# A change to a kernel

A Trainium2 kernel in raw Bass. Each change is traced through the code before it is run; then its result is given, and at the end why.

## The inputs

From the reference program:

~~~python
D_MODEL = 1024
BATCH = 1
SEQ = 2048
DEPTH = 1
MIX_WIDTH = D_MODEL
RG_WIDTH = MIX_WIDTH // 2
RG_BLOCKS = 8
RG_BLOCK = RG_WIDTH // RG_BLOCKS
CONV_WIDTH = 4
C_RG = 8.0
GLA_HEADS = 4
GLA_VAL = MIX_WIDTH - RG_WIDTH
GLA_KEY = GLA_VAL // 2
GLA_DK = GLA_KEY // GLA_HEADS
GLA_DV = GLA_VAL // GLA_HEADS
GATE_RANK = 16
GATE_NORM = 16.0
CHUNK = 64
IN_WIDTH = 2 * RG_WIDTH + 2 * GLA_KEY + 2 * GLA_VAL + GATE_RANK
N_GROUPS = 4
EXPERTS_PER_GROUP = 8
N_EXPERTS = N_GROUPS * EXPERTS_PER_GROUP
TOP_K = 2
D_EXPERT = D_MODEL
EXPERT_BLOCK = 128
EPS = 1e-6
kernel_name = "hymba_rglru_gla_hmoe_layer"
_drawn_inputs = setup_inputs
def setup_inputs(seed: int = 0) -> dict:
    key = jax.random.key(seed)
    ks = jax.random.split(key, 24)
    f32 = jnp.float32
    nrm = lambda k, shape, scale: jax.random.normal(k, shape, f32) * scale
    u = jax.random.uniform(ks[9], (DEPTH, RG_WIDTH), f32, minval=0.9, maxval=0.999)
    a0 = u ** (1.0 / C_RG)
    rg_lambda = jnp.log(a0) - jnp.log1p(-a0)
    return {
        "x": jax.random.normal(ks[0], (BATCH, SEQ, D_MODEL), f32),
        "norm_mix": 1.0 + nrm(ks[1], (DEPTH, D_MODEL), 0.02),
        "w_in": nrm(ks[2], (DEPTH, D_MODEL, IN_WIDTH), D_MODEL ** -0.5),
        "conv_w": nrm(ks[3], (DEPTH, CONV_WIDTH, RG_WIDTH), CONV_WIDTH ** -0.5),
        "conv_b": nrm(ks[4], (DEPTH, RG_WIDTH), 0.01),
        "w_rg_a": nrm(ks[5], (DEPTH, RG_BLOCKS, RG_BLOCK, RG_BLOCK), RG_BLOCK ** -0.5),
        "b_rg_a": nrm(ks[6], (DEPTH, RG_BLOCKS, RG_BLOCK), 0.01),
        "w_rg_x": nrm(ks[7], (DEPTH, RG_BLOCKS, RG_BLOCK, RG_BLOCK), RG_BLOCK ** -0.5),
        "b_rg_x": nrm(ks[8], (DEPTH, RG_BLOCKS, RG_BLOCK), 0.01),
        "rg_lambda": rg_lambda,
        "rg_norm": 1.0 + nrm(ks[10], (DEPTH, RG_WIDTH), 0.02),
        "w_alpha_up": nrm(ks[11], (DEPTH, GATE_RANK, GLA_KEY), GATE_RANK ** -0.5),
        "b_alpha": nrm(ks[12], (DEPTH, GLA_KEY), 0.01),
        "gla_norm": 1.0 + nrm(ks[13], (DEPTH, GLA_DV), 0.02),
        "w_out": nrm(ks[14], (DEPTH, MIX_WIDTH, D_MODEL), MIX_WIDTH ** -0.5),
        "norm_ffn": 1.0 + nrm(ks[15], (DEPTH, D_MODEL), 0.02),
        "w_router_group": nrm(ks[16], (DEPTH, D_MODEL, N_GROUPS), D_MODEL ** -0.5),
        "b_router_group": nrm(ks[17], (DEPTH, N_GROUPS), 0.01),
        "w_router_expert": nrm(ks[18], (DEPTH, D_MODEL, N_EXPERTS), D_MODEL ** -0.5),
        "b_router_expert": nrm(ks[19], (DEPTH, N_EXPERTS), 0.01),
        "w_exp_gate": nrm(ks[20], (DEPTH, N_EXPERTS, D_MODEL, D_EXPERT), D_MODEL ** -0.5),
        "w_exp_up": nrm(ks[21], (DEPTH, N_EXPERTS, D_MODEL, D_EXPERT), D_MODEL ** -0.5),
        "w_exp_down": nrm(ks[22], (DEPTH, N_EXPERTS, D_EXPERT, D_MODEL), D_EXPERT ** -0.5),
        "norm_final": 1.0 + nrm(ks[23], (D_MODEL,), 0.02),
    }
def setup_inputs(seed=0):
    import zlib
    import numpy as np
    out = dict(_drawn_inputs(seed))
    spreads = {}
    factors = {'b_rg_a': 33.571,
     'b_rg_x': 30.403,
     'b_alpha': 8.0,
     'gla_norm': 3.811,
     'b_router_group': 21.077,
     'b_router_expert': 12.573,
     'norm_final': 8.463,
     'rg_norm': 4.533,
     'norm_ffn': 3.444}
    for name, (base, spread) in spreads.items():
        noise = np.random.default_rng([zlib.crc32(name.encode()), seed]).standard_normal(out[name].shape)
        drawn = base * np.exp(spread * noise) if base else spread * noise
        out[name] = __import__('jax').numpy.asarray(drawn.astype(out[name].dtype))
    for name, factor in factors.items():
        out[name] = (out[name] * factor).astype(out[name].dtype)
    return out
~~~

## The kernel

This version passes the check below. Parts that the changes do not touch are left out, as marked.

~~~python
from contextlib import ExitStack
import concourse.bass as bass
from concourse import mybir
F32 = mybir.dt.float32
F32R = mybir.dt.float32r
I32 = mybir.dt.int32
U32 = mybir.dt.uint32
ALU = mybir.AluOpType
ACT = mybir.ActivationFunctionType
AX = mybir.AxisListType.X
P = 128
D = 1024
SEQ = 2048
KT = D // P
RG = 512
CT = RG // P
CONV = 4
HEADS = 4
DK = 64
DV = 128
HP = HEADS * DK // P
RANK = 16
CHUNK = 64
GT = 512
GROUPS = SEQ // GT
TT = GT // P
TILES = SEQ // P
NCH = GT // CHUNK
NG = 4
EPG = 8
NE = NG * EPG
NR = NG + NE
EPS = 1e-6
BLOCKS = (SEQ * 2 + NE * (P - 1) + P - 1) // P
SLOTS = (BLOCKS + 1) * P
GATE_NORM = 16.0
C_RG = 8.0
COL_X, COL_Y, COL_Q, COL_K, COL_V, COL_G, COL_A = 0, 512, 1024, 1280, 1536, 2048, 2560
IN_W = 2576
class Steps:
# ... lines 41 to 43 left out
        self.marks = {}
    def begin_loop(self, g):
        self.base, self.n, self.g = self.n, 0, g
        self.ahead, self.marks = self.marks, {}
    def tick(self, name=None):
        self.n += 1
        if name is not None:
            assert name not in self.marks, name
            self.marks[name] = self.n
        return self.sem, 1
# ... lines 54 to 57 left out
    def at(self, name, g):
        return self.sem, self.known.get("base", 0) + self.known.get("per", 1) * g + self.known.get(name, 1)
    def before(self, name):
        return self.sem, self.known.get("ahead", {}).get(name, 1)
    def table(self):
        return {**self.marks, "base": self.base, "per": self.n, "ahead": self.ahead}
RESULTS = ([(f"T{k}", "AV"[k % 2]) for k in range(KT)]
# ... lines 65 to 77 stand in the diff
def build(nc, T, known):
    tables = {}
    x_rows = T["x"].rearrange("b s d -> (b s) d")
    out_rows = T["out"].rearrange("b s d -> (b s) d")
    w_in = T["w_in"][0].rearrange("(k p) n -> p k n", p=P)
# ... lines 83 to 86 left out
    with ExitStack() as ctx:
# ... lines 88 to 92 left out
        ones = keep_sb("ones", [P, P])
        logits = keep_sb("logits", [P, TILES, NR])
# ... lines 95 to 102 left out
def mixer(nc, T, known, tables, x_rows, w_in, h_dram, hn_dram, ident, ones, logits, sem):
    with ExitStack() as ctx:
        def sb(name, shape, dt=F32):
            return ctx.enter_context(nc.sbuf_tensor(name, shape, dt))
        def ps(name, shape, dt=F32):
            return ctx.enter_context(nc.psum_tensor(name, shape, dt))
        wout = sb("wout", [P, KT, D])
        wal = sb("wal", [P, KT, RANK])
        wup = sb("wup", [RANK, HP * P])
# ... lines 112 to 118 left out
        lam = sb("lam", [P, CT])
        sp = sb("sp", [P, 4, CT])
# ... lines 121 to 123 left out
        rbias = sb("rbias", [P, NR])
        keepm = sb("keepm", [P, HEADS * P], U32)
        restart = sb("restart", [P, GT])
        ring = sb("ring", [P, 4, KT, P])
        wvg = sb("wvg", [P, KT, RG])
        xs = sb("xs", [P, TT, D])
        hnT = sb("hnT", [P, KT, GT])
        xr = sb("xr", [P, CT, GT + CONV - 1])
        xc = sb("xc", [P, CT, GT])
        yr = sb("yr", [P, CT, GT])
        rg_tmp = sb("rg_tmp", [P, 5, GT])
        rt, it, at_, th, uu = (rg_tmp[:, i] for i in range(5))
        junk = rg_tmp[:, 0:2].rearrange("p a b -> p (a b)")
        hcar = sb("hcar", [P, CT])
# ... lines 138 to 146 stand in the diff
        vt = sb("vt", [P, TT, RG])
        sg = sb("sg", [P, TT, RG])
# ... lines 149 to 156 stand in the diff
        attp = [ps(f"attp{i}", [P, HEADS * P]) for i in range(2)]
        kvp = ps("kvp", [P, 2, HP, DV])
        op = ps("op", [P, HEADS * DV])
        consts_in = sem("m_consts_in")
# ... lines 161 to 164 left out
        wvg_in = sem("m_wvg_in")
# ... lines 166 to 171 left out
        group_done = sem("m_group_done")
# ... lines 173 to 175 left out
        passed_v = sem("m_passed_v")
        S = {k: Steps(sem(f"m_steps_{k}"), known.get(k, {})) for k in "PAV"}
        PE_, A_, V_ = S["P"], S["A"], S["V"]
# ... lines 179 to 184 left out
        N_CONST = 15 + CONV + 4
        @block.sync
        def _(sync):
            def ring_load(i):
                c = tile_cols[i % 12]
                sync.dma_start(ring[:, i % 4], w_in[:, :, c:c + P]).then_inc(wring_in[i % 4], 16)
# ... lines 191 to 199 stand in the diff
            const(wup[:], T["w_alpha_up"][0])
            const(cb[:], T["conv_b"][0].rearrange("(c p) -> p c", p=P))
            const(gb[:, 0], T["b_rg_a"][0].rearrange("(c b) i -> (b i) c", b=2))
# ... lines 203 to 208 left out
            const(wrt[:, :, NG:NR], T["w_router_expert"][0].rearrange("(k p) n -> p k n", p=P))
            const(rbias[:, 0:NG], T["b_router_group"].partition_broadcast(P))
            const(rbias[:, NG:NR], T["b_router_expert"].partition_broadcast(P))
# ... lines 212 to 217 stand in the diff
                    src = T[w][0].rearrange("(c b) i j -> b i c j", b=2)[b]
                    const(bd[b * 64:(b + 1) * 64, i, :, b * 64:(b + 1) * 64], src)
            sync.dma_start(wout[:], T["w_out"][0].rearrange("(k p) n -> p k n", p=P)).then_inc(wout_in, 16)
            with sync.Fori(0, GROUPS) as g:
                sync.wait_ge(*PE_.at("T7", g))
# ... lines 223 to 253 left out
        def _(pool):
# ... lines 255 to 270 left out
            for k in range(KT):
                s = rgn[:, k:k + 1] if k < CT else glan[:]
                nc.gpsimd.tensor_scalar(wout[:, k], wout[:, k], s, None, ALU.mult).then_inc(wout_scaled, 1)
        @block.scalar
        def _(act):
# ... lines 276 to 287 stand in the diff
                    if t:
                        act.wait_ge(hn_stat, (TT + 1) * n + t)
                    nc.scalar.activation(junk, xs[:, t], ACT.Square, accum_out=stat[:, t:t + 1]).then_inc(hn_stat, 1)
# ... lines 291 to 296 stand in the diff
                def empty(name, dst, **kw):
                    i = ORDER.index(name)
                    func = kw.pop("func", ACT.Copy)
                    act.wait_ge(*PE_.at(name, g))
                    own()
                    nc.scalar.activation(dst, kw.pop("src", big[i % 4][:]), func, **kw).then_inc(*A.tick(kw_name(name)))
# ... lines 303 to 308 left out
                empty("AL", alow, src=big[ORDER.index("AL") % 4][0:RANK, :])
                for t in range(TT):
                    empty(f"V{t}", vt[:, t])
# ... lines 312 to 320 stand in the diff
                    empty(f"GA{c}", rt, func=ACT.Sigmoid, bias=gb[:, 0, c:c + 1])
                    empty(f"GX{c}", it, func=ACT.Sigmoid, bias=gb[:, 1, c:c + 1])
                    own()
                    nc.scalar.activation(at_, rt, ACT.Exp, scale=sp[:, 0, c:c + 1]).then_inc(*A.tick())
                    nc.scalar.activation(th, rt, ACT.Tanh, scale=sp[:, 3, c:c + 1]).then_inc(*A.tick(f"th{c}"))
# ... lines 326 to 383 stand in the diff
        @block.vector
        def _(dve):
            V = V_
            def own():
                dve.wait_ge(*V.now())
# ... lines 389 to 392 left out
            nc.vector.memset(hcar[:], 0.0).then_inc(*V.tick())
            nc.vector.memset(att[:], 0.0).then_inc(*V.tick())
            nc.vector.memset(st[:], 0.0).then_inc(*V.tick("zeroed"))
            dve.wait_ge(consts_made, 8)
            nc.vector.tensor_copy(keepm[:], attmask).then_inc(*V.tick())
            dve.wait_ge(*A_.before("p2"))
            nc.vector.tensor_scalar(sp[:, 1], lam[:], -1.0, 0.0, ALU.mult, ALU.max).then_inc(*V.tick())
            own()
            nc.vector.tensor_tensor(sp[:, 1], sp[:, 1], sp[:, 2], ALU.add).then_inc(*V.tick())
            own()
            nc.vector.tensor_scalar(sp[:, 0], sp[:, 1], -C_RG, None, ALU.mult).then_inc(*V.tick())
            nc.vector.tensor_scalar(sp[:, 3], sp[:, 1], C_RG, None, ALU.mult).then_inc(*V.tick("sp"))
            def norm_rows(n):
                dve.wait_ge(hn_stat, (TT + 1) * n + TT)
                if not isinstance(n, int):
                    dve.wait_ge(hn_ready, TT * n)
                nc.vector.tensor_scalar(stat[:, 4:8], stat[:, 0:4], 1.0 / D, EPS, ALU.mult, ALU.add).then_inc(hn_rs, 1)
                dve.wait_ge(hn_stat, (TT + 1) * (n + 1))
                nc.vector.reciprocal(stat[:, 12:16], stat[:, 8:12]).then_inc(hn_rs, 1)
                dve.wait_ge(hn_rs, 2 * n + 2)
                for t in range(TT):
                    nc.vector.tensor_scalar(xs[:, t], xs[:, t], stat[:, 12 + t:13 + t], None, ALU.mult).then_inc(hn_ready, 1)
            norm_rows(0)
            dve.sem_inc(group_done, 1)
            with dve.Fori(0, GROUPS) as g:
                V.begin_loop(g)
                def result(name):
                    dve.wait_ge(*PE_.at(name, g))
                    own()
                    return big[ORDER.index(name) % 4]
                for k in range(1, KT, 2):
                    b = result(f"T{k}")
                    nc.vector.tensor_scalar(hnT[:, k], b[:], nmix[:, k:k + 1], None, ALU.mult).then_inc(*V.tick(f"e:T{k}"))
# ... lines 426 to 434 left out
                nc.vector.tensor_copy(xr[:, :, 0:CONV - 1], xr[:, :, GT:GT + CONV - 1]).then_inc(*V.tick("halo"))
                for c in range(HP):
                    b = result(f"L{c}")
                    dve.wait_ge(*A_.at(f"a:L{c}", g))
# ... lines 439 to 445 stand in the diff
                def rg(c):
                    dve.wait_ge(*A_.at(f"th{c}", g))
                    own()
                    nc.vector.tensor_scalar(uu, th, 1.0, None, ALU.add).then_inc(*V.tick())
# ... lines 450 to 454 left out
                    nc.vector.tensor_tensor(it, it, xc[:, c], ALU.mult).then_inc(*V.tick())
                    dve.wait_ge(*A_.at(f"sq{c}", g))
                    own()
                    nc.vector.tensor_tensor(uu, th, it, ALU.mult).then_inc(*V.tick())
                    own()
# ... lines 460 to 570 stand in the diff
        @block.tensor
        def _(pe):
            pe.wait_ge(consts_made, 8)
            pe.wait_ge(consts_in, 16 * N_CONST)
            with pe.Fori(0, GROUPS) as g:
                PE_.begin_loop(g)
                def bank(name):
                    i = ORDER.index(name)
                    if i >= 4:
                        E = A_ if EMPTIED_BY[ORDER[i - 4]] == "A" else V_
                        pe.wait_ge(*E.at("e:" + ORDER[i - 4], g))
                    return big[i % 4]
# ... lines 583 to 591 left out
                def channels(i):
                    n = tile_names[i]
                    b = bank(n)
                    pe.wait_ge(wring_in[i % 4], 48 * g + 16 * (i // 4 + 1))
                    for k in range(KT):
                        m = nc.tensor.matmul(b[:], ring[:, i % 4, k], hnT[:, k], start=(k == 0), stop=(k == KT - 1))
                    m.then_inc(*PE_.tick(n))
                def tokens(n, t):
                    b = bank(f"{n}{t}")
                    pe.wait_ge(wvg_in, 32 * g + (16 if n == "V" else 32))
                    for k in range(KT):
                        m = nc.tensor.matmul(b[:], hnT[:, k, t * P:(t + 1) * P], wvg[:, k], start=(k == 0), stop=(k == KT - 1))
                    m.then_inc(*PE_.tick(f"{n}{t}"))
                def gates(c):
                    for i, n in enumerate((f"GA{c}", f"GX{c}")):
# ... lines 607 to 637 stand in the diff
                        for c in range(HP):
                            tt = 2 * q + t
                            m = nc.tensor.transpose(b[:, (t * HP + c) * P:(t * HP + c + 1) * P],
                                                    qk[:, HP + c, tt * P:(tt + 1) * P], ident[:])
                    m.then_inc(*PE_.tick(f"KE{q}"))
# ... lines 643 to 646 left out
                def scores(t):
                    if t >= 2:
                        pe.wait_ge(*V_.at(f"keep{t-2}", g))
                    else:
                        pe.wait_ge(*V_.at("ks", g))
                    for i, h in enumerate(by_rows):
                        if i == HP:
                            m.then_inc(*PE_.tick())
                            rows_apart()
                        r, c = slice(DK * (h % 2), DK * (h % 2) + DK), h // 2
                        m = nc.tensor.matmul(attp[t % 2][:, h * P:(h + 1) * P], ks[r, c, t * P:(t + 1) * P],
                                             qk[r, c, t * P:(t + 1) * P], start=True, stop=True)
                    m.then_inc(*PE_.tick(f"att{t}"))
                def outer(t):
# ... lines 661 to 674 left out
                def attend(t):
# ... lines 676 to 678 left out
                    for h in range(HEADS):
                        cs = slice(h * DV, (h + 1) * DV)
                        m = nc.tensor.matmul(op[:, cs], att[:, t % 2, h * P:(h + 1) * P], vt[:, t, cs],
                                             start=(h == 0), stop=False, skip_group_check=True)
                    for ch in range(2):
# ... lines 684 to 688 left out
                        for i, h in enumerate(by_rows):
# ... lines 690 to 694 left out
                            m = nc.tensor.matmul(op[tk, h * DV:(h + 1) * DV], qk[r, c, t * P + CHUNK * ch:t * P + CHUNK * (ch + 1)],
                                                 st[r, j % 2, c], start=False, stop=(ch == 1), skip_group_check=True)
# ... lines 697 to 718 stand in the diff
                        m = nc.tensor.transpose(b[:, h * P:(h + 1) * P], ot[:, t, h * DV:(h + 1) * DV], ident[:])
                    m.then_inc(*PE_.tick(f"YT{t}"))
# ... lines 721 to 735 stand in the diff
                        pe.wait_ge(*V_.at(f"hn{t}", g))
                        for k in range(4):
                            kk = 4 * q + k
                            m = nc.tensor.transpose(b[:, k * P:(k + 1) * P], hn2[t % 2][:, kk * P:(kk + 1) * P], ident[:])
                        m.then_inc(*PE_.tick(f"H{t}{q}"))
                    b = bank(f"R{t}")
                    pe.wait_ge(*A_.at(f"e:H{t}0", g))
                    pe.wait_ge(*V_.at(f"e:H{t}1", g))
# ... lines 744 to 755 stand in the diff
        def sb(name, shape, dt=F32):
            return ctx.enter_context(nc.sbuf_tensor(name, shape, dt))
# ... lines 758 to 916 left out
def experts(nc, T, slot_dram, hn_dram, y_dram, ident, btab, sem):
    KU = 4
    UNITS = 12
    STAGE = 4
    UW = KU * 512
    with ExitStack() as ctx:
        def sb(name, shape, dt=F32):
            return ctx.enter_context(nc.sbuf_tensor(name, shape, dt))
# ... lines 925 to 942 left out
        w_in = [sem(f"e_w_in{u}") for u in range(UNITS)]
# ... lines 944 to 1080 left out
        def _(dve):
# ... lines 1082 to 1089 left out
            def h_half(n, b):
                dve.wait_ge(gelu_done, 2 * b + n + 1)
                hs = hb[:, n * 512:(n + 1) * 512]
# ... lines 1093 to 1189 left out
        def sb(name, shape, dt=F32):
            return ctx.enter_context(nc.sbuf_tensor(name, shape, dt))
# ... lines 1192 to 1252 left out
def kernel(**inputs):
# ... lines 1254 to 1258 left out
    for _ in range(2):
        nc = bacc.Bacc("TRN2", target_bir_lowering=False, num_devices=1)
        T = {n: nc.dram_tensor(f"in_{n}", a.shape, mybir.dt.from_np(a.dtype), kind="ExternalInput").ap()
             for n, a in arrays.items()}
        T["out"] = nc.dram_tensor("out_0", (1, SEQ, D), F32, kind="ExternalOutput").ap()
# ... lines 1264 to 1266 left out
~~~

## The check

Each version is built for the chip and then run in the instruction-level simulator with its race detector on. The run must end, and the outputs must be finite and agree with the reference within bounds. A version can fail by a data race, a semaphore race, a deadlock, NaN or inf, wrong values, a read of memory that it has not written, or a refusal by the build. The simulator fills memory that was never written with NaN and refuses most reads of bytes that still belong to an earlier tile.

## Change 1, to the kernel above

~~~diff
--- before.py
+++ after.py
@@ -65,13 +65,12 @@
            + [(f"X{c}", "A") for c in range(CT)] + [("AL", "A")]
            + [(f"V{t}", "A") for t in range(TT)] + [("L0", "V"), ("L1", "V")]
            + [("GA0", "A"), ("GX0", "A")] + [(n, "V") for n in ("Q0", "Q1", "K0", "K1")]
-           + [("GA1", "A"), ("GX1", "A")] + [(f"Y{c}", "A") for c in range(CT)]
-           + [("GA2", "A"), ("GX2", "A"), ("G0", "V"), ("G1", "V")]
-           + [("GA3", "A"), ("GX3", "A"), ("G2", "V"), ("G3", "V"), ("KE0", "V"), ("KE1", "V"), ("SS", "V")]
-           + [(f"YT{t}", "A") for t in range(TT)]
+           + [("GA1", "A"), ("GX1", "A"), ("Y0", "A"), ("Y1", "A"), ("KE0", "V"), ("KE1", "V")]
+           + [("GA2", "A"), ("GX2", "A"), ("Y2", "A"), ("Y3", "A"), ("GA3", "A"), ("GX3", "A")]
+           + [("G0", "V"), ("G1", "V"), ("YT0", "A"), ("G2", "V"), ("SS", "V"), ("YT1", "A"), ("G3", "V"), ("YT2", "A")]
            + [r for t in range(TT) for r in
-              ([(f"O{t}{n}{h}", "V") for n in range(2) for h in "rg"]
-               + ([(f"H{t-1}{q}", "AV"[q]) for q in range(2)] + [(f"R{t-1}", "V")] if t else []))]
+              ([(f"O{t}{n}", "V") for n in range(2)]
+               + ([(f"H{t-1}{q}", "AV"[q]) for q in range(2)] + [(f"R{t-1}", "V")] if t else [("YT3", "A")]))]
            + [(f"H{TT-1}{q}", "AV"[q]) for q in range(2)] + [(f"R{TT-1}", "V")])
 ORDER = [r for r, _ in RESULTS]
 EMPTIED_BY = dict(RESULTS)
@@ -138,9 +137,9 @@
         alow = uu[0:RANK]
         qk = sb("qk", [P, 4, GT])
         ks = sb("ks", [P, HP, GT])
-        z1 = sb("z1", [P, HP, GT])
+        z_all = sb("z_all", [P, 2 * HP, GT])
+        z1, z2 = z_all[:, 0:HP], z_all[:, HP:]
         attmask = z1[:, 0]
-        z2 = sb("z2", [P, HP, GT])
         bb = sb("bb", [P, HP, GT])
         dc = sb("dc", [P, HP, NCH])
         keT = sb("keT", [P, TT, HP * P])
@@ -149,8 +148,10 @@
         att = sb("att", [P, 2, HEADS * P])
         st = sb("st", [P, 2, HP, DV])
         ot = sb("ot", [P, TT, RG])
+        yT = z_all[:, 0:CT]
+        osq = sb("osq", [P, 2, DV])
         hres = [hnT[:, 6:8, :].rearrange("p a b -> p (a b)"), bb[:].rearrange("p a b -> p (a b)")]
-        stat = sb("stat", [P, 96])
+        stat = sb("stat", [P, 64])
         hn2 = [hnT[:, 2 + 2 * i:4 + 2 * i, :].rearrange("p a b -> p (a b)") for i in range(2)]
         hn2T = hnT[:, 0:2, :].rearrange("p a (b t) -> p (a b) t", t=P)
         big = [ps(f"big{i}", [P, 512]) for i in range(4)]
@@ -191,9 +192,6 @@
             def const(dst, src):
                 sync.dma_start(dst, src, allow_slow_non_contiguous=True).then_inc(consts_in, 16)
             sync.dma_start(xs[:], x_rows[0:GT].rearrange("(t p) d -> p t d", p=P)).then_inc(x_in, 16)
-            for i in range(4):
-                ring_load(i)
-            sync.dma_start(wvg[:], w_in[:, :, COL_V:COL_V + RG]).then_inc(wvg_in, 16)
             const(nmix[:], T["norm_mix"][0].rearrange("(k p) -> p k", p=P))
             const(nffn[:], T["norm_ffn"].partition_broadcast(P))
             const(wal[:], w_in[:, :, COL_A:COL_A + RANK])
@@ -212,6 +210,9 @@
             for j in range(CONV):
                 sync.dma_start(cw[:, :, j], T["conv_w"][0, j].rearrange("(c p) -> p c", p=P),
                                allow_slow_non_contiguous=True).then_inc(consts_in, 16)
+            for i in range(4):
+                ring_load(i)
+            sync.dma_start(wvg[:], w_in[:, :, COL_V:COL_V + RG]).then_inc(wvg_in, 16)
             sync.wait_ge(prep, 1)
             for i, w in enumerate(("w_rg_a", "w_rg_x")):
                 for b in range(2):
@@ -276,12 +277,13 @@
             A = A_
             def own():
                 act.wait_ge(*A.now())
-            act.wait_ge(consts_in, 16 * N_CONST)
-            nc.scalar.activation(sp[:, 0], lam[:], ACT.Abs).then_inc(*A.tick("p0"))
-            own()
-            nc.scalar.activation(sp[:, 1], sp[:, 0], ACT.Exp, scale=-1.0).then_inc(*A.tick("p1"))
-            own()
-            nc.scalar.activation(sp[:, 2], sp[:, 1], ACT.Ln, bias=1.0).then_inc(*A.tick("p2"))
+            def softplus():
+                act.wait_ge(consts_in, 16 * N_CONST)
+                nc.scalar.activation(sp[:, 0], lam[:], ACT.Abs).then_inc(*A.tick("p0"))
+                own()
+                nc.scalar.activation(sp[:, 1], sp[:, 0], ACT.Exp, scale=-1.0).then_inc(*A.tick("p1"))
+                own()
+                nc.scalar.activation(sp[:, 2], sp[:, 1], ACT.Ln, bias=1.0).then_inc(*A.tick("p2"))
             def norm_stats(n):
                 act.wait_ge(x_in, 16 * (n + 1))
                 for t in range(TT):
@@ -291,6 +293,7 @@
                 act.wait_ge(hn_rs, 2 * n + 1)
                 nc.scalar.activation(stat[:, 8:12], stat[:, 4:8], ACT.Sqrt).then_inc(hn_stat, 1)
             norm_stats(0)
+            softplus()
             act.wait_ge(*V_.before("sp"))
             with act.Fori(0, GROUPS) as g:
                 A.begin_loop(g)
@@ -312,9 +315,9 @@
                 for c in range(HP):
                     empty(f"L{c}", z1[:, c], func=ACT.Abs, bias=bal[:, c:c + 1])
                 own()
-                nc.scalar.activation(z1[:], z1[:], ACT.Exp, scale=-1.0).then_inc(*A.tick())
+                nc.scalar.activation(z1, z1, ACT.Exp, scale=-1.0).then_inc(*A.tick())
                 own()
-                nc.scalar.activation(z1[:], z1[:], ACT.Ln, bias=1.0).then_inc(*A.tick("ln"))
+                nc.scalar.activation(z1, z1, ACT.Ln, bias=1.0).then_inc(*A.tick("ln"))
                 def gates(c):
                     if c:
                         act.wait_ge(*V_.at(f"scan{c-1}", g))
@@ -326,58 +329,70 @@
                     act.wait_ge(*V_.at(f"oma{c}", g))
                     own()
                     nc.scalar.activation(th, th, ACT.Sqrt).then_inc(*A.tick(f"sq{c}"))
+                def attended(t):
+                    act.wait_ge(*PE_.at(f"o{t}", g))
+                    nc.scalar.activation(ot[:, t], op[:], ACT.Copy).then_inc(*A.tick(f"o{t}"))
+                    for h in range(HEADS):
+                        if h % 2 == 0:
+                            own()
+                        j = 32 + t * HEADS + h
+                        nc.scalar.activation(osq[:, h % 2], ot[:, t, h * DV:(h + 1) * DV],
+                                             ACT.Square, accum_out=stat[:, j:j + 1]).then_inc(*A.tick(f"os{t}" if h == HEADS - 1 else None))
+                def root(name, cols):
+                    act.wait_ge(*V_.at(name, g))
+                    own()
+                    nc.scalar.activation(cols, cols, ACT.Sqrt).then_inc(*A.tick("rt:" + name))
+                def silu(t):
+                    empty(f"G{t}", sg[:, t], func=ACT.Sigmoid)
+                def turned(t):
+                    empty(f"YT{t}", yT[:, :, t * P:(t + 1) * P], src=big[ORDER.index(f"YT{t}") % 4][:].rearrange("p (h t) -> p h t", h=HEADS))
                 gates(0)
                 act.wait_ge(*V_.at("b", g))
                 own()
-                nc.scalar.activation(z1[:], bb[:], ACT.Exp, scale=1.0 / GATE_NORM).then_inc(*A.tick("eb"))
-                nc.scalar.activation(z2[:], bb[:], ACT.Exp, scale=-1.0 / GATE_NORM).then_inc(*A.tick("enb"))
+                nc.scalar.activation(z1, bb[:], ACT.Exp, scale=1.0 / GATE_NORM).then_inc(*A.tick("eb"))
+                nc.scalar.activation(z2, bb[:], ACT.Exp, scale=-1.0 / GATE_NORM).then_inc(*A.tick("enb"))
                 last = bb[:].rearrange("p a (n c) -> p a n c", c=CHUNK)[:, :, :, CHUNK - 1]
                 nc.scalar.activation(dc[:], last, ACT.Exp, scale=1.0 / GATE_NORM).then_inc(*A.tick("dc"))
-                gates(1)
                 act.wait_ge(*V_.at("bend", g))
                 own()
-                nc.scalar.activation(z1[:], z1[:], ACT.Exp, scale=1.0 / GATE_NORM).then_inc(*A.tick("eend"))
-                for c in range(CT):
+                nc.scalar.activation(z1, z1, ACT.Exp, scale=1.0 / GATE_NORM).then_inc(*A.tick("eend"))
+                gates(1)
+                for c in range(2):
                     empty(f"Y{c}", yr[:, c], func=ACT.Gelu_apprx_tanh)
                 gates(2)
-                for t in range(2):
-                    empty(f"G{t}", sg[:, t], func=ACT.Sigmoid)
+                empty("Y2", yr[:, 2], func=ACT.Gelu_apprx_tanh)
+                attended(0)
+                empty("Y3", yr[:, 3], func=ACT.Gelu_apprx_tanh)
                 gates(3)
-                for t in range(2, TT):
-                    empty(f"G{t}", sg[:, t], func=ACT.Sigmoid)
-                act.wait_ge(*V_.at(f"scan{CT-1}", g))
-                norm_stats(g + 1)
+                silu(0)
+                root("oms0", stat[:, 48:52])
+                attended(1)
+                silu(1)
                 for c in range(CT):
                     act.wait_ge(*V_.at(f"y{c}", g))
                     own()
                     nc.scalar.activation(xc[:, c], yr[:, c], ACT.Square).then_inc(*A.tick(f"ysq{c}"))
-                for t in range(TT):
-                    act.wait_ge(*PE_.at(f"o{t}", g))
-                    nc.scalar.activation(ot[:, t], op[:], ACT.Copy).then_inc(*A.tick(f"o{t}"))
-                    own()
-                    for h in range(HEADS):
-                        j = 32 + t * HEADS + h
-                        nc.scalar.activation(junk[:, 0:DV] if h % 2 else junk[:, DV:2 * DV], ot[:, t, h * DV:(h + 1) * DV],
-                                             ACT.Square, accum_out=stat[:, j:j + 1]).then_inc(*A.tick(f"os{t}{h}"))
-                        own()
-                act.wait_ge(*V_.at("oms", g))
-                own()
-                nc.scalar.activation(stat[:, 64:84], stat[:, 64:84], ACT.Sqrt).then_inc(*A.tick("ort"))
-                for t in range(TT):
-                    empty(f"YT{t}", qk[:, :, t * P:(t + 1) * P], src=big[ORDER.index(f"YT{t}") % 4][:].rearrange("p (h t) -> p h t", h=HEADS))
+                turned(0)
+                silu(2)
+                root("oms1", stat[:, 52:56])
+                attended(2)
+                root("yms", uu)
+                turned(1)
+                silu(3)
+                root("oms2", stat[:, 56:60])
+                norm_stats(g + 1)
+                attended(3)
+                turned(2)
+                root("oms3", stat[:, 60:64])
+                turned(3)
                 for t in range(TT + 1):
+                    if t:
+                        empty(f"H{t-1}0", hn2T[:, 0:4], src=big[ORDER.index(f"H{t-1}0") % 4][:].rearrange("p (k t) -> p k t", k=4))
                     if t < TT:
                         act.wait_ge(*V_.at(f"h{t}", g))
                         own()
                         nc.scalar.activation(junk, hres[t % 2], ACT.Square, accum_out=stat[:, 16 + t:17 + t]).then_inc(*A.tick(f"hsq{t}"))
-                        act.wait_ge(*V_.at(f"hms{t}", g))
-                        own()
-                        nc.scalar.activation(stat[:, 20 + t:21 + t], stat[:, 20 + t:21 + t], ACT.Sqrt).then_inc(*A.tick(f"hrt{t}"))
-                    if t:
-                        i = ORDER.index(f"H{t-1}0")
-                        act.wait_ge(*PE_.at(f"H{t-1}0", g))
-                        own()
-                        nc.scalar.activation(hn2T[:, 0:4], big[i % 4][:].rearrange("p (k t) -> p k t", k=4), ACT.Copy).then_inc(*A.tick(f"e:H{t-1}0"))
+                        root(f"hms{t}", stat[:, 20 + t:21 + t])
                 for i in range(2):
                     act.wait_ge(h_out[i], 64 * (g + 1))
                 tables["A"] = A.table()
@@ -439,7 +454,7 @@
                     nc.vector.tensor_scalar(z2[:, c], b[:], bal[:, c:c + 1], 0.0, ALU.add, ALU.min).then_inc(*V.tick(f"e:L{c}"))
                 dve.wait_ge(*A_.at("ln", g))
                 own()
-                nc.vector.tensor_tensor(z2[:], z2[:], z1[:], ALU.subtract).then_inc(*V.tick())
+                nc.vector.tensor_tensor(z2, z2, z1, ALU.subtract).then_inc(*V.tick())
                 for c in range(HP):
                     own()
                     nc.vector.tensor_tensor_scan(bb[:, c], restart[:], z2[:, c], 0.0, ALU.mult, ALU.add).then_inc(*V.tick("b" if c == HP - 1 else None))
@@ -460,111 +475,133 @@
                     nc.vector.tensor_tensor_scan(xc[:, c], at_, uu, hcar[:, c:c + 1], ALU.mult, ALU.add).then_inc(*V.tick(f"scan{c}"))
                     own()
                     nc.vector.tensor_copy(hcar[:, c:c + 1], xc[:, c, GT - 1:GT]).then_inc(*V.tick())
+                def keep(t):
+                    dve.wait_ge(*PE_.at(f"att{t}", g))
+                    if t >= 2:
+                        dve.wait_ge(*PE_.at(f"o{t-2}", g))
+                    own()
+                    dve.sem_inc(passed_v, 1)
+                    nc.vector.copy_predicated(att[:, t % 2], keepm[:], attp[t % 2][:]).then_inc(*V.tick(f"keep{t}"))
+                def state(j):
+                    t, ch = divmod(j - 1, 2)
+                    dve.wait_ge(*PE_.at(f"kv{t}", g))
+                    if ch:
+                        dve.wait_ge(*PE_.at(f"oc{t}", g))
+                    elif t:
+                        dve.wait_ge(*PE_.at(f"o{t-1}", g))
+                    own()
+                    for c in range(HP):
+                        nc.vector.scalar_tensor_tensor(st[:, j % 2, c], st[:, (j + 1) % 2, c], dc[:, c, j - 1:j],
+                                                       kvp[:, ch, c], ALU.mult, ALU.add).then_inc(*V.tick(f"st{j}" if c else None))
+                def silu(t):
+                    b = result(f"G{t}")
+                    dve.wait_ge(*A_.at(f"a:G{t}", g))
+                    nc.vector.tensor_tensor(sg[:, t], b[:], sg[:, t], ALU.mult).then_inc(*V.tick(f"e:G{t}"))
+                def mean_sq(t):
+                    dve.wait_ge(*A_.at(f"os{t}", g))
+                    own()
+                    nc.vector.tensor_scalar(stat[:, 48 + 4 * t:52 + 4 * t], stat[:, 32 + 4 * t:36 + 4 * t], 1.0 / DV, EPS,
+                                            ALU.mult, ALU.add).then_inc(*V.tick(f"oms{t}"))
+                def norm_heads(t):
+                    dve.wait_ge(*A_.at(f"rt:oms{t}", g))
+                    own()
+                    nc.vector.reciprocal(stat[:, 48 + 4 * t:52 + 4 * t], stat[:, 48 + 4 * t:52 + 4 * t]).then_inc(*V.tick())
+                    own()
+                    for h in range(HEADS):
+                        cs = slice(h * DV, (h + 1) * DV)
+                        j = 48 + t * HEADS + h
+                        nc.vector.scalar_tensor_tensor(ot[:, t, cs], ot[:, t, cs], stat[:, j:j + 1], sg[:, t, cs],
+                                                       ALU.mult, ALU.mult).then_inc(*V.tick(f"on{t}" if h == HEADS - 1 else None))
                 rg(0)
                 for i, n in enumerate(("Q0", "Q1", "K0", "K1")):
                     b = result(n)
                     nc.vector.tensor_copy(qk[:, i], b[:]).then_inc(*V.tick("e:" + n))
                 dve.wait_ge(*A_.at("enb", g))
                 own()
-                nc.vector.scalar_tensor_tensor(qk[:, 0:HP], qk[:, 0:HP], DK ** -0.5, z1[:], ALU.mult, ALU.mult).then_inc(*V.tick("qs"))
-                nc.vector.tensor_tensor(ks[:], qk[:, HP:], z2[:], ALU.mult).then_inc(*V.tick("ks"))
+                nc.vector.scalar_tensor_tensor(qk[:, 0:HP], qk[:, 0:HP], DK ** -0.5, z1, ALU.mult, ALU.mult).then_inc(*V.tick("qs"))
+                nc.vector.tensor_tensor(ks[:], qk[:, HP:], z2, ALU.mult).then_inc(*V.tick("ks"))
                 own()
                 for c in range(HP):
                     bc = bb[:, c].rearrange("p (n c) -> p n c", c=CHUNK)
                     nc.vector.tensor_tensor(z1[:, c].rearrange("p (n c) -> p n c", c=CHUNK),
                                             bc[:, :, CHUNK - 1:CHUNK].to_broadcast([P, NCH, CHUNK]), bc,
                                             ALU.subtract).then_inc(*V.tick("bend" if c else None))
-                rg(1)
                 dve.wait_ge(*A_.at("eend", g))
                 own()
-                nc.vector.tensor_tensor(qk[:, HP:], qk[:, HP:], z1[:], ALU.mult).then_inc(*V.tick("ke"))
-                rg(2)
-                for t in range(2):
-                    b = result(f"G{t}")
-                    dve.wait_ge(*A_.at(f"a:G{t}", g))
-                    nc.vector.tensor_tensor(sg[:, t], b[:], sg[:, t], ALU.mult).then_inc(*V.tick(f"e:G{t}"))
-                rg(3)
-                for t in range(2, TT):
-                    b = result(f"G{t}")
-                    dve.wait_ge(*A_.at(f"a:G{t}", g))
-                    nc.vector.tensor_tensor(sg[:, t], b[:], sg[:, t], ALU.mult).then_inc(*V.tick(f"e:G{t}"))
-                for c in range(CT):
-                    dve.wait_ge(*A_.at(f"e:Y{c}", g))
-                    own()
-                    nc.vector.tensor_tensor(yr[:, c], xc[:, c], yr[:, c], ALU.mult).then_inc(*V.tick(f"y{c}"))
-                norm_rows(g + 1)
+                nc.vector.tensor_tensor(qk[:, HP:], qk[:, HP:], z1, ALU.mult).then_inc(*V.tick("ke"))
+                rg(1)
                 for q in range(2):
                     b = result(f"KE{q}")
                     nc.vector.tensor_copy(keT[:, 2 * q:2 * q + 2], b[:].rearrange("p (t c) -> p t c", t=2)).then_inc(*V.tick(f"e:KE{q}"))
-                def keep(t):
-                    dve.wait_ge(*PE_.at(f"att{t}", g))
-                    if t >= 2:
-                        dve.wait_ge(*PE_.at(f"o{t-2}", g))
-                    own()
-                    dve.sem_inc(passed_v, 1)
-                    nc.vector.copy_predicated(att[:, t % 2], keepm[:], attp[t % 2][:]).then_inc(*V.tick(f"keep{t}"))
                 keep(0)
-                for t in range(TT):
-                    for ch in range(2):
-                        j = 2 * t + ch
-                        if ch == 0:
-                            dve.wait_ge(*PE_.at(f"kv{t}", g))
-                            if t:
-                                dve.wait_ge(*PE_.at(f"o{t-1}", g))
-                        if ch == 1:
-                            dve.wait_ge(*PE_.at(f"oc{t}", g))
-                            own()
-                        else:
-                            own()
-                        for c in range(HP):
-                            nc.vector.scalar_tensor_tensor(st[:, (j + 1) % 2, c], st[:, j % 2, c], dc[:, c, j:j + 1],
-                                                           kvp[:, ch, c], ALU.mult, ALU.add).then_inc(*V.tick(f"st{j+1}" if c else None))
-                        if ch == 0 and t + 1 < TT:
-                            keep(t + 1)
+                state(1)
+                keep(1)
+                rg(2)
+                state(2)
+                mean_sq(0)
+                state(3)
+                keep(2)
+                rg(3)
+                silu(0)
+                norm_heads(0)
+                state(4)
+                mean_sq(1)
+                for c in range(CT):
+                    dve.wait_ge(*A_.at(f"e:Y{c}", g))
+                    own()
+                    nc.vector.tensor_tensor(yr[:, c], xc[:, c], yr[:, c], ALU.mult).then_inc(*V.tick(f"y{c}"))
+                silu(1)
+                state(5)
+                keep(3)
+                silu(2)
+                norm_heads(1)
+                state(6)
+                mean_sq(2)
                 b = result("SS")
-                nc.vector.tensor_scalar(stat[:, 80:84], b[:, 0:TT], 1.0 / RG, EPS, ALU.mult, ALU.add).then_inc(*V.tick("e:SS"))
-                dve.wait_ge(*A_.at(f"os{TT-1}{HEADS-1}", g))
+                nc.vector.tensor_scalar(uu, b[:], 1.0 / RG, EPS, ALU.mult, ALU.add).then_inc(*V.tick("e:SS"))
+                V.marks["yms"] = V.n
+                silu(3)
+                norm_heads(2)
+                dve.wait_ge(*A_.at("rt:yms", g))
                 own()
-                nc.vector.tensor_scalar(stat[:, 64:80], stat[:, 32:48], 1.0 / DV, EPS, ALU.mult, ALU.add).then_inc(*V.tick("oms"))
-                dve.wait_ge(*A_.at("ort", g))
-                nc.vector.reciprocal(stat[:, 64:84], stat[:, 64:84]).then_inc(*V.tick("rs"))
+                nc.vector.reciprocal(uu, uu).then_inc(*V.tick())
                 own()
-                for t in range(TT):
-                    for h in range(HEADS):
-                        cs = slice(h * DV, (h + 1) * DV)
-                        j = 64 + t * HEADS + h
-                        nc.vector.scalar_tensor_tensor(ot[:, t, cs], ot[:, t, cs], stat[:, j:j + 1], sg[:, t, cs],
-                                                       ALU.mult, ALU.mult).then_inc(*V.tick(f"on{t}" if h == HEADS - 1 else None))
+                for c in range(CT):
+                    nc.vector.tensor_tensor(yr[:, c], yr[:, c], uu, ALU.mult).then_inc(*V.tick("yn" if c == CT - 1 else None))
+                norm_rows(g + 1)
+                state(7)
+                state(8)
+                mean_sq(3)
+                norm_heads(3)
                 for t in range(TT + 1):
                     if t < TT:
                         for n in range(2):
                             hs = hres[t % 2][:, n * 512:(n + 1) * 512]
-                            b = result(f"O{t}{n}r")
+                            b = result(f"O{t}{n}")
                             dve.wait_ge(hres_in[t % 2], 32 * g + 16 * (t // 2 + 1))
-                            nc.vector.scalar_tensor_tensor(hs, b[:], stat[:, 80 + t:81 + t], hs, ALU.mult, ALU.add).then_inc(*V.tick(f"e:O{t}{n}r"))
-                            b = result(f"O{t}{n}g")
-                            nc.vector.tensor_tensor(hs, b[:], hs, ALU.add).then_inc(*V.tick(f"e:O{t}{n}g"))
-                            if n:
-                                V.marks[f"h{t}"] = V.n
+                            nc.vector.tensor_tensor(hs, b[:], hs, ALU.add).then_inc(*V.tick(f"e:O{t}{n}"))
+                        V.marks[f"h{t}"] = V.n
+                    if t:
+                        b = result(f"H{t-1}1")
+                        nc.vector.tensor_copy(hn2T[:, 4:8], b[:].rearrange("p (k t) -> p k t", k=4)).then_inc(*V.tick(f"e:H{t-1}1"))
+                    if t < TT:
                         dve.wait_ge(*A_.at(f"hsq{t}", g))
+                        own()
                         nc.vector.tensor_scalar(stat[:, 20 + t:21 + t], stat[:, 16 + t:17 + t], 1.0 / D, EPS, ALU.mult, ALU.add).then_inc(*V.tick(f"hms{t}"))
-                        dve.wait_ge(*A_.at(f"hrt{t}", g))
+                    if t:
+                        b = result(f"R{t-1}")
+                        nc.vector.tensor_tensor(logits[:, bass.ds(g * TT + t - 1, 1), :], b[:, 0:NR].rearrange("p (a n) -> p a n", a=1),
+                                                rbias[:].rearrange("p (a n) -> p a n", a=1),
+                                                ALU.add).then_inc(*(V.tick(f"e:R{t-1}") if t < TT else (group_done, 1)))
+                    if t < TT:
+                        dve.wait_ge(*A_.at(f"rt:hms{t}", g))
+                        own()
                         nc.vector.reciprocal(stat[:, 24 + t:25 + t], stat[:, 20 + t:21 + t]).then_inc(*V.tick())
                         own()
                         if t >= 2:
                             dve.wait_ge(h_out[t % 2], 64 * g + 32)
                             dve.wait_ge(*PE_.at(f"H{t-2}1", g))
                         nc.vector.scalar_tensor_tensor(hn2[t % 2], hres[t % 2], stat[:, 24 + t:25 + t], nffn[:], ALU.mult, ALU.mult).then_inc(*V.tick(f"hn{t}"))
-                    if t:
-                        b = result(f"H{t-1}1")
-                        nc.vector.tensor_copy(hn2T[:, 4:8], b[:].rearrange("p (k t) -> p k t", k=4)).then_inc(*V.tick(f"e:H{t-1}1"))
-                        b = result(f"R{t-1}")
-                        if t < TT:
-                            nc.vector.tensor_tensor(logits[:, bass.ds(g * TT + t - 1, 1), :], b[:, 0:NR].rearrange("p (a n) -> p a n", a=1),
-                                                    rbias[:].rearrange("p (a n) -> p a n", a=1), ALU.add).then_inc(*V.tick(f"e:R{t-1}"))
-                        else:
-                            nc.vector.tensor_tensor(logits[:, bass.ds(g * TT + t - 1, 1), :], b[:, 0:NR].rearrange("p (a n) -> p a n", a=1),
-                                                    rbias[:].rearrange("p (a n) -> p a n", a=1), ALU.add).then_inc(group_done, 1)
                 for i in range(2):
                     dve.wait_ge(h_out[i], 64 * (g + 1))
                 tables["V"] = V.table()
@@ -607,31 +644,7 @@
                         b = bank(n)
                         pe.wait_ge(*V_.at(f"xc{c}", g))
                         nc.tensor.matmul(b[:], bd[:, i, c], xc[:, c], start=True, stop=True).then_inc(*PE_.tick(n))
-                for i in range(4):
-                    channels(i)
-                b = bank("AL")
-                for k in range(KT):
-                    m = nc.tensor.matmul(b[0:RANK, :], wal[:, k], hnT[:, k], start=(k == 0), stop=(k == KT - 1))
-                m.then_inc(*PE_.tick("AL"))
-                for t in range(TT):
-                    tokens("V", t)
-                for c in range(HP):
-                    b = bank(f"L{c}")
-                    pe.wait_ge(*A_.at("e:AL", g))
-                    nc.tensor.matmul(b[:], wup[:, c * P:(c + 1) * P], alow, start=True, stop=True).then_inc(*PE_.tick(f"L{c}"))
-                gates(0)
-                for i in range(4, 8):
-                    channels(i)
-                gates(1)
-                for i in range(8, 12):
-                    channels(i)
-                gates(2)
-                tokens("G", 0)
-                tokens("G", 1)
-                gates(3)
-                tokens("G", 2)
-                tokens("G", 3)
-                for q in range(2):
+                def decayed_keys(q):
                     b = bank(f"KE{q}")
                     pe.wait_ge(*V_.at("ke", g))
                     for t in range(2):
@@ -697,22 +710,7 @@
                         PE_.marks[f"oc{t}" if ch == 0 else f"o{t}"] = PE_.n + 1
                         if ch == 1:
                             m.then_inc(*PE_.tick())
-                scores(0)
-                outer(0)
-                for t in range(TT):
-                    if t + 1 < TT:
-                        scores(t + 1)
-                    attend(t)
-                    if t + 1 < TT:
-                        outer(t + 1)
-                b = bank("SS")
-                pe.wait_ge(*A_.at(f"ysq{CT-1}", g))
-                for t in range(TT):
-                    for c in range(CT):
-                        m = nc.tensor.matmul(b[:, t:t + 1], xc[:, c, t * P:(t + 1) * P], ones[:, 0:1],
-                                             start=(c == 0), stop=(c == CT - 1))
-                m.then_inc(*PE_.tick("SS"))
-                for t in range(TT):
+                def turn_o(t):
                     b = bank(f"YT{t}")
                     pe.wait_ge(*V_.at(f"on{t}", g))
                     for h in range(HEADS):
@@ -721,15 +719,13 @@
                 def out(t):
                     for n in range(2):
                         ns = slice(n * 512, (n + 1) * 512)
-                        b = bank(f"O{t}{n}r")
-                        for k in range(CT):
-                            m = nc.tensor.matmul(b[:], yr[:, k, t * P:(t + 1) * P], wout[:, k, ns], start=(k == 0), stop=(k == CT - 1))
-                        m.then_inc(*PE_.tick(f"O{t}{n}r"))
-                        b = bank(f"O{t}{n}g")
+                        b = bank(f"O{t}{n}")
+                        pe.wait_ge(*V_.at("yn", g))
                         pe.wait_ge(*A_.at(f"e:YT{t}", g))
-                        for k in range(CT):
-                            m = nc.tensor.matmul(b[:], qk[:, k, t * P:(t + 1) * P], wout[:, CT + k, ns], start=(k == 0), stop=(k == CT - 1))
-                        m.then_inc(*PE_.tick(f"O{t}{n}g"))
+                        for k in range(KT):
+                            y = yr[:, k, t * P:(t + 1) * P] if k < CT else yT[:, k - CT, t * P:(t + 1) * P]
+                            m = nc.tensor.matmul(b[:], y, wout[:, k, ns], start=(k == 0), stop=(k == KT - 1))
+                        m.then_inc(*PE_.tick(f"O{t}{n}"))
                 def router(t):
                     for q in range(2):
                         b = bank(f"H{t}{q}")
@@ -744,12 +740,62 @@
                     for k in range(KT):
                         m = nc.tensor.matmul(b[:, 0:NR], hn2T[:, k], wrt[:, k], start=(k == 0), stop=(k == KT - 1))
                     m.then_inc(*PE_.tick(f"R{t}"))
+                for i in range(4):
+                    channels(i)
+                b = bank("AL")
+                for k in range(KT):
+                    m = nc.tensor.matmul(b[0:RANK, :], wal[:, k], hnT[:, k], start=(k == 0), stop=(k == KT - 1))
+                m.then_inc(*PE_.tick("AL"))
+                for t in range(TT):
+                    tokens("V", t)
+                for c in range(HP):
+                    b = bank(f"L{c}")
+                    pe.wait_ge(*A_.at("e:AL", g))
+                    nc.tensor.matmul(b[:], wup[:, c * P:(c + 1) * P], alow, start=True, stop=True).then_inc(*PE_.tick(f"L{c}"))
+                gates(0)
+                for i in range(4, 8):
+                    channels(i)
+                gates(1)
+                channels(8)
+                channels(9)
+                decayed_keys(0)
+                decayed_keys(1)
+                gates(2)
+                scores(0)
+                outer(0)
+                scores(1)
+                channels(10)
+                attend(0)
+                channels(11)
+                outer(1)
+                scores(2)
+                gates(3)
+                tokens("G", 0)
+                attend(1)
+                tokens("G", 1)
+                turn_o(0)
+                outer(2)
+                scores(3)
+                tokens("G", 2)
+                attend(2)
+                b = bank("SS")
+                for c in range(CT):
+                    pe.wait_ge(*A_.at(f"ysq{c}", g))
+                    m = nc.tensor.matmul(b[:], ones[:], xc[:, c], start=(c == 0), stop=(c == CT - 1))
+                m.then_inc(*PE_.tick("SS"))
+                turn_o(1)
+                tokens("G", 3)
+                outer(3)
+                turn_o(2)
+                attend(3)
                 pe.wait_ge(wout_scaled, KT)
                 for t in range(TT + 1):
                     if t < TT:
                         out(t)
                     if t:
                         router(t - 1)
+                    else:
+                        turn_o(3)
                 tables["P"] = PE_.table()
 def route(nc, slot_dram, ident, ones, logits, dest, wts, btab, sem):
     with ExitStack() as ctx:
~~~

### Trace

1. The hunks, in order.
   - RESULTS: new order of the results that share `big[i % 4]`; the O results merge to `O{t}{n}`; YT3 moves behind O01.
   - Buffers: `z_all` [P,4,512] holds `z1`, `z2`, and later `yT`; `osq` is new; `stat` shrinks from 96 to 64 columns.
   - Sync: the four `ring_load` calls and the first `wvg` load move behind the constants.
   - Scalar prelude: the three activations on `sp` become `softplus()`, called after `norm_stats(0)`.
   - Scalar loop: new helpers `attended`, `root`, `silu`, `turned`, and a new order; `norm_stats(g + 1)` moves late.
   - Vector loop: `keep`, `state`, `silu`, `mean_sq`, `norm_heads` are interleaved with `rg`; SS is now a whole [P,512] tile in `uu`; `norm_rows(g + 1)` moves late.
   - Tensor: `decayed_keys`, `turn_o`, a merged `out`, and the new issue order.

2. Does the tensor issue order agree with RESULTS? By index: L1 18, GA0 19, GX0 20, Q0..K1 21-24, GA1 25, GX1 26, Y0 27, Y1 28, KE0 29, KE1 30, GA2 31, GX2 32, Y2 33, Y3 34, GA3 35, GX3 36, G0 37, G1 38, YT0 39, G2 40, SS 41, YT1 42, G3 43, YT2 44, O00 45, O01 46, YT3 47, O10 48, O11 49, H00 50, H01 51, R0 52, up to R3 65. The calls `channels(8)`, `channels(9)`, `decayed_keys`, `gates(2)` and onwards give the same sequence. The last four results sit in banks 2, 3, 0, 1, and T0..T3 reuse them behind `group_done` from R3, whose matmuls waited for e:H30 and e:H31. The orders agree.

3. Buffers. `z1` and `z2` are last read by "ke" and "ks". `yT` is first written by `turned(0)` after YT0, which waits for `on0`, issued behind "ke" with an `own()` between. Next group's L0 write follows the out matmuls, since TensorE completes in order. The highest `stat` column is 63, from `root("oms3", stat[:, 60:64])`. `osq[:, h % 2]` is reused at h=2 behind an `own()`, and h=3 is covered by the same wait. The Square and Copy operands are legal for ScalarE. This closes.

4. `uu` and `junk`. SS writes `uu` after `rg(3)` behind the `own()` in `result`; Scalar's root waits for "yms"; Vector's reciprocal waits for "rt:yms". The "scan3" wait before `norm_stats(g + 1)` is removed, but `root("yms", uu)` stands earlier on Scalar and its mark lies after scan3. The matmul `ones[:]` by `xc[:, c]` gives the column sum on every partition, as the new [P,512] scale needs. No fault there.

5. State double buffer. `state(1)` writes st[1] and reads st[0]; `state(2)` waits `oc0` before writing st[0]; `state(3)` waits `kv1` and `o0`; `state(8)` waits `oc3`. These match the old parity. `attend(3)` needs st7, which Vector issues after `norm_rows(g + 1)`; that needs Scalar's `norm_stats(g + 1)`, placed before `attended(3)`. In the loop this pair makes progress: Scalar issues the squares, Vector raises `hn_rs`, Scalar issues the Sqrt. The bodies of `outer` and of the hres loads in sync are left out, so their waits are not judged.

6. The same pair in the prelude, where `softplus()` moved. New Scalar order: `norm_stats(0)`, then `softplus()`. Inside `norm_stats(0)`: `act.wait_ge(x_in, 16)`, four Squares that raise `hn_stat` to 4, then `act.wait_ge(hn_rs, 2 * n + 1)`, thus hn_rs >= 1, then the Sqrt. Who raises `hn_rs` to 1? The printed increments are in `norm_rows`: the tensor_scalar into `stat[:, 4:8]`, `.then_inc(hn_rs, 1)`, and the reciprocal after it.

7. Does Vector reach `norm_rows(0)` without `softplus`? Vector's prelude, which no hunk alters, runs: memsets, `dve.wait_ge(consts_made, 8)`, the copy to `keepm`, then `dve.wait_ge(*A_.before("p2"))`, the four operations on `sp`, and only then `norm_rows(0)`. The hunk headers confirm this: line 439 maps to 454 and the preceding hunk ends with that same offset of 15, so nothing changed between.

8. What value does that wait ask for? `before` returns `known.get("ahead", {}).get(name, 1)`. On the second build p2 is mark 3, as p0, p1, p2 are the first three ticks of Scalar. Even the default of 1 is above zero. Can anything raise Scalar's step semaphore earlier? The instructions of `norm_stats` raise `hn_stat`, not `A.tick`. The three prelude ticks are all in `softplus()`. The semaphore is 0 when Scalar stops.

9. Running both by hand: Scalar stands at hn_rs >= 1 with hn_rs = 0. Vector stands at Scalar steps >= 3 with the count at 0. Scalar's next tick stands behind its wait; Vector's first `hn_rs` increment stands behind its own. Before the change Scalar issued p0, p1, p2 first, so Vector passed to `norm_rows(0)`. Could queueing help? A wait on the engine's own stream stands in front of later instructions, and the Trainium skill page on PSUM states that the ScalarE and VectorE queues are strict FIFO, so p0 does not overtake. The cycle is closed on every schedule.

10. Sync's moved loads do not break the cycle: x and the constants still arrive, but neither missing increment comes from a DMA. TensorE cannot supply them either; its T transposes depend on the normalised rows.

11. Weighing: the loop's reordering, the aliases and the bank ring hold as far as printed. The prelude cycle between `norm_stats(0)` and the "p2" wait is certain and is met before the first group, ahead of any possible race. The forecast is a run that stops with Scalar and Vector waiting on each other.

Verdict before the run: it deadlocks (chance of passing: 3 in 100).

### Result

The version deadlocked.

~~~text
DeadlockException: Deadlock detected!
simulate(): machine quiescent with 21 timeline(s) still parked — deadlock:
  core 0 I-1806: parked on SemWait { wait: SyncWait { sync_type: semaphore, id: 117, ant_name: Some("m_group_done"), wait_mode: sem_ge_reg, wait_value: None, wait_reg: Some("PE_tmp_1802") }, receive_overhead_ns: 12 }
  core 0 I-2774: parked on SemWait { wait: SyncWait { sync_type: semaphore, id: 96, ant_name: Some("barrier_Pool_Activation_PE_DVE_SP_gather"), wait_mode: sem_ge_imm, wait_value: Some(4), wait_reg: None }, receive_overhead_ns: 8 }
  core 0 I-280: parked on SemWait { wait: SyncWait { sync_type: semaphore, id: 116, ant_name: Some("m_hn_rs"), wait_mode: sem_ge_imm, wait_value: Some(1), wait_reg: None }, receive_overhead_ns: 8 }
  core 0 I-4404: parked on SemWait { wait: SyncWait { sync_type: semaphore, id: 122, ant_name: Some("m_steps_P"), wait_mode: sem_ge_reg, wait_value: None, wait_reg: Some("SP_tmp_90") }, receive_overhead_ns: 0 }
  core 0 I-871: parked on SemWait { wait: SyncWait { sync_type: semaphore, id: 123, ant_name: Some("m_steps_A"), wait_mode: sem_ge_imm, wait_value: Some(3), wait_reg: None }, receive_overhead_ns: 7 }
[cut]
~~~

## Trying a fix

Steps 6 to 9 found this fault. I-280 is Scalar at `m_hn_rs` >= 1, I-871 is Vector at `m_steps_A` >= 3. Moving Vector's `sp` block behind `norm_rows(0)` breaks the cycle and keeps `norm_stats(0)` ahead of the constants; restoring Scalar's order would lose that.

~~~diff
--- before.py
+++ after.py
@@ -411,11 +411,4 @@
             dve.wait_ge(consts_made, 8)
             nc.vector.tensor_copy(keepm[:], attmask).then_inc(*V.tick())
-            dve.wait_ge(*A_.before("p2"))
-            nc.vector.tensor_scalar(sp[:, 1], lam[:], -1.0, 0.0, ALU.mult, ALU.max).then_inc(*V.tick())
-            own()
-            nc.vector.tensor_tensor(sp[:, 1], sp[:, 1], sp[:, 2], ALU.add).then_inc(*V.tick())
-            own()
-            nc.vector.tensor_scalar(sp[:, 0], sp[:, 1], -C_RG, None, ALU.mult).then_inc(*V.tick())
-            nc.vector.tensor_scalar(sp[:, 3], sp[:, 1], C_RG, None, ALU.mult).then_inc(*V.tick("sp"))
             def norm_rows(n):
                 dve.wait_ge(hn_stat, (TT + 1) * n + TT)
@@ -429,4 +422,11 @@
                     nc.vector.tensor_scalar(xs[:, t], xs[:, t], stat[:, 12 + t:13 + t], None, ALU.mult).then_inc(hn_ready, 1)
             norm_rows(0)
+            dve.wait_ge(*A_.before("p2"))
+            nc.vector.tensor_scalar(sp[:, 1], lam[:], -1.0, 0.0, ALU.mult, ALU.max).then_inc(*V.tick())
+            own()
+            nc.vector.tensor_tensor(sp[:, 1], sp[:, 1], sp[:, 2], ALU.add).then_inc(*V.tick())
+            own()
+            nc.vector.tensor_scalar(sp[:, 0], sp[:, 1], -C_RG, None, ALU.mult).then_inc(*V.tick())
+            nc.vector.tensor_scalar(sp[:, 3], sp[:, 1], C_RG, None, ALU.mult).then_inc(*V.tick("sp"))
             dve.sem_inc(group_done, 1)
             with dve.Fori(0, GROUPS) as g:
~~~

Vector now raises `hn_rs` to 1 with nothing needed from `softplus()`, so Scalar finishes `norm_stats(0)`, issues p0 to p2, and Vector then passes its "p2" wait. `norm_rows` takes no step tick, so every mark of V keeps its number, and Scalar still waits for "sp" before the loop. The remaining risk is in the reordered loop, chiefly the left-out waits of sync and of `outer`, which the deadlock hid. Chance of passing: 85 in 100.

The patched version passed the check.

The run confirms that this placement breaks the prelude cycle, and that the reordered loop completes and agrees with the reference in the simulator; the patched version was not run on a chip. The patch cures the fault and keeps Scalar's new order. It leaves one order in place that was there before: the first `group_done` increment still stands behind the "p2" wait and the `sp` operations. By the printed lines the block could also follow `dve.sem_inc(group_done, 1)`.

## Why change 1 failed

A wait can be met only if the increment that it counts does not itself stand behind that wait, through any chain of engines. The rule comes from the code's waits, together with the strict FIFO order of the ScalarE and VectorE queues on the Trainium skill's PSUM page.

Before the change, Scalar issued p0 to p2 ahead of `norm_stats(0)`, which protected Vector's lines. The skill's hang guide lists unsatisfiable semaphore waits as a cause of hangs, so a chip would hang too (not run).

The trace in hindsight. The trace's forecast was right. Steps 6 to 9 decided it. Step 1 is inexact: the loads "move behind the constants", yet the four `const(bd[...])` loads of `w_rg_a` and `w_rg_x` still follow them. That does not touch the finding. Step 10 rests on left-out TensorE lines for its T transposes; the message confirms only that TensorE is parked on `m_group_done`. Step 5 takes the wait before st7 from left-out lines of `attend`. In the failing run Scalar and Vector stopped before the loop, so the reordered loop work was never tested there. The patched version keeps the loop's reordering and passes, which settles what steps 2 to 5 left open, for the simulator only.

To carry over. When a block that raises one semaphore is moved behind a wait on one engine, check whether the increment that this wait counts stands, directly or through a chain of engines, behind a wait for that block. Check straight-line preludes as carefully as the reordered loop.
